# Hybrid attention, state-space and memory block with mixture-of-experts feed-forward

A Trainium2 kernel in Tile, and a series of changes to it. Each change is traced through the code, then its result is given.

The projections are a list of jobs cut into 70 quarters: SP loads weight halves into slots 7, 8 and 9, `split` makes F32R high and low parts in slots 10, 11 and 12, and `product` runs three matmuls per weight chunk and token half into PSUM. Between quarters `advance` steps the attention(), ssm() and memory() generators, always taking the ready one with the lowest cost count. Afterwards the router picks experts, and eight groups of four experts are dispatched by one-hot matmuls, with weights streamed through the slots in `RING` and sums kept in four `acc` banks. Slots in `GEN` are separate one-buffer tiles, the other slots are ranges of one arena tile. Tile adds the semaphores from the order in which the code emits reads and writes.

## The inputs

The reference program's inputs, by name, type and shape:

~~~text
x: float32 [1, 256, 1024]
mem: float32 [1, 256, 1024]
positions: int32 [1, 256]
g_mix: float32 [1, 1024]
g_mem: float32 [1, 1024]
w_in: float32 [1, 1024, 5060]
lam_re: float32 [1, 32, 64]
lam_im: float32 [1, 32, 64]
log_dt: float32 [1, 32]
b_re: float32 [1, 32, 64, 16]
b_im: float32 [1, 32, 64, 16]
c_re: float32 [1, 32, 16, 64]
c_im: float32 [1, 32, 16, 64]
d_skip: float32 [1, 512]
w_glu: float32 [1, 512, 512]
g_q: float32 [1, 64]
g_k: float32 [1, 64]
g_qm: float32 [1, 128]
g_km: float32 [1, 128]
w_mem_kv: float32 [1, 1024, 1024]
w_up_ssm: float32 [1, 512, 1024]
w_up_dsa: float32 [1, 512, 1024]
w_up_mem: float32 [1, 512, 1024]
w_out: float32 [1, 1024, 1024]
g_ffn: float32 [1, 1024]
w_group: float32 [1, 1024, 4]
b_group: float32 [1, 4]
w_expert: float32 [1, 1024, 32]
b_expert: float32 [1, 4, 8]
w_gate: float32 [1, 32, 1024, 512]
w_up: float32 [1, 32, 1024, 512]
w_down: float32 [1, 32, 512, 1024]
~~~

## The kernel

This version passes the check below. Parts that the changes do not touch are left out, as marked.

~~~python
from contextlib import ExitStack
import numpy as np
import concourse.bass as bass
import concourse.tile as tile
from concourse import mybir
from concourse._compat import with_exitstack
F32 = mybir.dt.float32
F32R = mybir.dt.float32r
BF16 = mybir.dt.bfloat16
I32 = mybir.dt.int32
I16 = mybir.dt.int16
U16 = mybir.dt.uint16
AF = mybir.ActivationFunctionType
ALU = mybir.AluOpType
AX = mybir.AxisListType
PSUM = bass.MemoryType.PSUM
D = 1024
T = 256
EPS = 1e-6
NE = 32
FF = 512
CAP = 32
TWO_PI = 6.283185307179586
PI_LO = 3.1415925
MAGIC = 12582912.0
CW1 = 6.28125
CW2 = float((np.array([TWO_PI - CW1], np.float32).view(np.uint32) & np.uint32(0xFFFFF000)).view(np.float32)[0])
CW3 = TWO_PI - CW1 - CW2
RSQRT_MAGIC = float(0x5F3759DF)
NEG = -3.0e38
MARK = -3.4e38
THR = -3.35e38
MS = 128.0 ** -0.5
SLOT = 2048
PAR = dict(b=[4.8], pg=(), pm=4, ml=3, a0=0.0, s0=0.0, m0=5.0, warm=9, warm2=5, warm3=[3, 1])
NSLOT = 25
GEN = (1, 2, 3, 4, 5, 6, 10, 11, 12, 13, 18, 24)
FIXED = [s for s in range(NSLOT) if s not in GEN]
def _offsets(widths):
    off, o = {}, 0
    for k, w in widths.items():
        off[k] = (o, o + w)
        o += w
    return off, o
_EARLY = dict(halfpi=1, mask4=4, dskip=4, lre=16, lim=16, ldt=16, inv=32, iota=256, ident=128, gq=64,
              gk=64, gqm=128, gkm=128)
_LATE = dict(gffn=8, gff=8, bias=36, wr=288, tri=128, ones=128)
E_OFF, E_END = _offsets(_EARLY)
L_OFF, L_END = _offsets(_LATE)
MISC = 7 * 256 - E_END - 16
@with_exitstack
def hybrid_kernel(ctx: ExitStack, tc: tile.TileContext, A: dict, out: bass.AP, dbg=None):
    nc = tc.nc
    dbg = dbg or {}
    V, G, S, PE, SP = nc.vector, nc.gpsimd, nc.scalar, nc.tensor, nc.sync
    def dump(name, ap):
        if name in dbg:
            SP.dma_start(dbg[name], ap)
    def dump_sum(name, hi, lo):
        if name in dbg:
            t = sl(23, 0, 1024, b=4, t=T)
            V.tensor_tensor(t, hi, lo, ALU.add)
            SP.dma_start(dbg[name], t)
    pool = ctx.enter_context(tc.tile_pool(name="pool", bufs=1))
    arena = pool.tile([128, len(FIXED), SLOT], F32, name="arena")
    cur = {}
    def new(s, dt=F32):
        if s in GEN:
            cur[s] = pool.tile([128, SLOT], dt, tag=f"s{s}", name=f"s{s}")
    early = pool.tile([128, E_END], F32, name="early")
    g8 = pool.tile([128, 2, 8], F32, name="g8")
    misc = pool.tile([128, MISC], F32, name="misc")
    used = [0]
    def mi(*shape):
        n = int(np.prod(shape))
        v = misc[:, used[0]:used[0] + n]
        used[0] += n
        assert used[0] <= MISC, used[0]
        return v if len(shape) == 1 else v.rearrange("p (a b) -> p a b", a=shape[0])
    def sl(s, off, n, /, **dims):
        v = (cur[s] if s in GEN else arena[:, FIXED.index(s)])[:, off:off + n]
        if dims:
            names = list(dims)
            v = v.rearrange("p (" + " ".join(names) + ") -> p " + " ".join(names), **{k: dims[k] for k in names[:-1]})
        return v
    def ec(k):
        return early[:, E_OFF[k][0]:E_OFF[k][1]]
    ident, iota, halfpi = ec("ident"), ec("iota"), ec("halfpi")
    pp = ExitStack()
    PJ = pp.enter_context(tc.tile_pool(name="PJ", bufs=3, space=PSUM))
    TP = pp.enter_context(tc.tile_pool(name="TP", bufs=1, space=PSUM))
    AT = pp.enter_context(tc.tile_pool(name="AT", bufs=4, space=PSUM))
    def pj():
        return PJ.tile([128, 512], F32, tag="pj", name="pj")
    def tp():
        return TP.tile([128, 512], F32, tag="tp", name="tp")
    def at():
        return AT.tile([128, 512], F32, tag="at", name="at")
# ... lines 99 to 104 left out
    mT = [sl(s, 0, 2048, k=8, t=T) for s in (3, 4)]
    xT_raw, mT_raw = sl(5, 0, 2048, k=8, t=T), sl(6, 0, 2048, k=8, t=T)
    RAW, SPL = (7, 8, 9), (10, 11, 12)
    places = {"gd": 5, "gm": 3, "gs": 4, "yd": 6, "ym": 13, "ys": 24, "ysp": 18}
    made = {}
    def gate(n):
        if "g" + n not in made:
            new(places["g" + n])
            made["g" + n] = sl(places["g" + n], 0, 2048, t=2, d=D)
        return made["g" + n]
    def pair_of(n):
        if n not in made:
            new(places[n], F32R)
            made[n] = [sl(places[n], 1024 * i, 1024, k=4, t=T) for i in range(2)]
        return made[n]
    toks = [sl(*at_, 1024, t=2, c=512) for at_ in ((0, 0), (0, 1024), (13, 1024))]
    qT, qiT = sl(14, 0, 1024, k=4, t=T), sl(14, 1024, 512, k=2, t=T)
    kbd = sl(14, 1536, 512)
    a_tok, kibd, sneg = sl(15, 0, 904, t=2, c=452), sl(15, 904, 512), sl(15, 1416, 512, t=2, s=T)
    kmT, qmT = sl(16, 0, 1024, k=4, t=T), sl(16, 1024, 1024, k=4, t=T)
    vm, uT = sl(17, 0, 1024, t=2, c=512), sl(17, 1024, 1024, k=4, t=T)
    lC, lAB = sl(18, 0, 1024).rearrange("p (g k h) -> p g k h", g=16, k=2), \
        sl(18, 1024, 1024).rearrange("p (q w s) -> p q w s", q=4, w=2)
    mem_tok = sl(22, 0, 2048, t=2, d=D)
    sms = [sl(22, 1024 * i, 1024, h=4, s=T) for i in range(2)]
    PTs = [sl(23, 1024 * i, 1024).rearrange("p (k h q) -> p k h q", k=2, h=4) for i in range(2)]
    caus, cneg = sl(24, 0, 512, t=2, s=T), sl(24, 512, 512, t=2, s=T)
    Zp = [sl(24, 1024 + 512 * i, 512).rearrange("p (g r h) -> p g r h", g=16, r=2) for i in range(2)]
    SP.dma_start(g8, A["g8"])
    SP.dma_start(xT_raw[:, 0:2], A["xT"][:, 0:2])
    warm = sl(24, 0, 512).bitcast(BF16)
    G.memset(warm, 0.0)
    S.activation(warm[:, 512:513], warm[:, 0:1], AF.Copy, scale=1.0)
    wps = at()
    for _ in range(PAR["warm"]):
        PE.matmul(wps, lhsT=warm[:, 0:128], rhs=warm[:, 0:512], start=True, stop=True)
    jobs = []
    quarters = []
    halves_q = []
    def job(name, lhs, srcs, w, evac):
        j = dict(name=name, lhs=lhs, srcs=srcs, w=w, evac=evac, kts=4 * len(srcs), w2={}, ps=None, done=False)
        jobs.append(j)
        for i in range(2 * len(srcs)):
            if i % 2 == 0:
                halves_q.append((j, i // 2))
            quarters.append((j, i, len(halves_q) - 1))
        return j
    nload = [0]
    def load_half(n):
        while nload[0] <= n and nload[0] < len(halves_q):
            j, i = halves_q[nload[0]]
            dst = sl(RAW[nload[0] % 3], 0, 4 * j["w"], k=4, w=j["w"])
            if nload[0] == 0:
                for k in range(0, 4, 2):
                    SP.dma_start(dst[:, k:k + 2], j["srcs"][i][:, k:k + 2])
                    if k == 0:
                        SP.dma_start(xT_raw[:, 2:4], A["xT"][:, 2:4])
            else:
                SP.dma_start(dst, j["srcs"][i])
            nload[0] += 1
    def split(q):
        if q >= len(quarters):
            return
        j, i, hc = quarters[q]
        load_half(hc)
        w = j["w"]
        src = sl(RAW[hc % 3], 2 * w * (i % 2), 2 * w)
        new(SPL[q % 3], F32R)
        hi, lo = (sl(SPL[q % 3], 1024 * n, 2 * w) for n in range(2))
        j["w2"][i] = [v.rearrange("p (k w) -> p k w", k=2) for v in (hi, lo)]
        S.copy(hi, src)
        (G if q % PAR['pm'] == PAR['pm'] - 1 else V).tensor_tensor(lo, src, hi, ALU.subtract)
        if i % 2 == 1:
            load_half(hc + 3)
    def product(q):
        j, i, _ = quarters[q]
        if j["ps"] is None:
            j["ps"] = [pj() for _ in range(2)]
        w = j["w"]
        hi, lo = j["w2"][i]
        lhs = j["lhs"]() if callable(j["lhs"]) else j["lhs"]
        last = 2 * i + 2 == j["kts"]
        for k, tt in [(k, tt) for tt in range(2) for k in range(2)] if last else \
                [(k, tt) for k in range(2) for tt in range(2)]:
                kt = 2 * i + k
                ps = j["ps"][tt][:, :w]
                lh, ll = (lhs[n][:, kt, tt * 128:tt * 128 + 128] for n in range(2))
                PE.matmul(ps, lhsT=lh, rhs=hi[:, k], start=kt == 0, stop=False)
                PE.matmul(ps, lhsT=lh, rhs=lo[:, k], start=False, stop=False)
                PE.matmul(ps, lhsT=ll, rhs=hi[:, k], start=False, stop=kt == j["kts"] - 1)
        if 2 * i + 2 == j["kts"]:
            for tt in range(2):
                j["evac"](tt, j["ps"][tt][:, :w])
            j["ps"] = None
            j["done"] = True
    rx, rm, rxh = mi(2), mi(2), mi(2)
    def scaled(dst, r):
        def ev(tt, ps):
            S.activation(dst[:, tt, :], ps, AF.Copy, scale=r[:, tt:tt + 1])
        return ev
    def gated(n, nh):
        def ev(tt, ps):
            S.activation(gate(n)[:, tt, 512 * nh:512 * nh + 512], ps, AF.Tanh, scale=rxh[:, tt:tt + 1])
        return ev
    def halves(ap):
        return [ap[:, 0:4, :], ap[:, 4:8, :]]
# ... lines 211 to 213 left out
    def merge(n, nh, first):
        def ev(tt, ps):
            gt = gate(n)[:, tt, 512 * nh:512 * nh + 512]
            m = mg[:, tt, 512 * nh:512 * nh + 512]
            if first:
                V.scalar_tensor_tensor(m, gt, 1.0, ps, ALU.add, ALU.mult)
            else:
                V.scalar_tensor_tensor(gt, gt, 1.0, ps, ALU.add, ALU.mult)
                (V if n == "s" else G).tensor_tensor(m, m, gt, ALU.add)
        return ev
    def glu_ev(tt, ps):
        S.activation(tg[:, tt, :], ps, AF.Tanh, scale=0.5)
    def out_ev(nh):
        def ev(tt, ps):
            xs = x_tok[:, tt, 512 * nh:512 * nh + 512]
            V.scalar_tensor_tensor(xs, ps, 0.5, xs, ALU.mult, ALU.add)
        return ev
    Ju = job("u", hT, halves(A["w_u"]), 512, scaled(toks[0], rx))
    Ja = job("a", hT, halves(A["w_a"]), 452, scaled(a_tok, rx))
    Jq = job("q", hT, halves(A["w_q"]), 512, scaled(toks[1], rx))
    Jkm = job("km", mT, halves(A["w_km"]), 512, scaled(toks[0], rm))
    Jvm = job("vm", mT, halves(A["w_vm"]), 512, scaled(vm, rm))
    Jqm = job("qm", hT, halves(A["w_qm"]), 512, scaled(toks[2], rx))
    def gates(n, b):
        return [job("g" + n, hT, halves(A["w_g"][2 * b + nh]), 512, gated(n, nh)) for nh in range(2)]
    def ups(n, b):
        return [job(n, lambda: pair_of("y" + n), [A["w_upb"][b, nh]], 512, merge(n, nh, n == "d")) for nh in range(2)]
    Jgd, Jgm = gates("d", 1), gates("m", 2)
    Jgs = gates("s", 0)
    Jd, Jm = ups("d", 1), ups("m", 2)
    Jglu = job("glu", lambda: pair_of("ysp"), [A["w_glu"]], 512, glu_ev)
    Js = ups("s", 0)
    Jo = [job("o", mgT, halves(A["w_o"][nh]), 512, out_ev(nh)) for nh in range(2)]
    load_half(0)
    SP.dma_start(xT_raw[:, 4:8], A["xT"][:, 4:8])
    load_half(1)
    SP.dma_start(x_tok, A["x"].rearrange("(t p) d -> p t d", p=128))
    SP.dma_start(early, A["early"])
    load_half(2)
    posr, posc = sl(23, 256, 256).bitcast(I32), sl(23, 512, 2).bitcast(I32)
    SP.dma_start(posr, A["pos_row"])
    SP.dma_start(posc, A["pos_col"])
    SP.dma_start(sl(21, 0, 1024), A["ssm_bc"])
    bre, bim, cre, cim = (sl(21, 256 * i, 256, g=16, h=16) for i in range(4))
    mem_there = dict(done=False)
    def load_memory():
        mem_there["done"] = True
        SP.dma_start(mT_raw, A["memT"])
        SP.dma_start(mem_tok, A["mem"].rearrange("(t p) d -> p t d", p=128))
    def split_T(dst, raw, g):
        for k in range(8):
            yield 0.4
            S.activation(dst[0][:, k], raw[:, k], AF.Copy, scale=g[:, k:k + 1])
            V.scalar_tensor_tensor(dst[1][:, k], raw[:, k], g[:, k:k + 1], dst[0][:, k], ALU.mult, ALU.subtract)
    junk = sl(23, 1536, 512).bitcast(BF16)
    def sumsq(dst, src):
        for tt in range(2):
            S.activation(junk, src[:, tt, :], AF.Square, accum_out=dst[:, tt:tt + 1])
    newton = mi(3, 16)
    newton_n = [0]
    def inv_sqrt(v, n):
        w = v.shape[1]
        b = newton_n[0] % 2
        newton_n[0] += 1
        h, y, t = (newton[:, i, 8 * b:8 * b + w] for i in range(3))
        V.tensor_scalar(v, v, 1.0 / n, EPS, ALU.mult, ALU.add)
        V.tensor_scalar(y.bitcast(I32), v.bitcast(I32), -0.5, RSQRT_MAGIC, ALU.mult, ALU.add)
        V.tensor_scalar_mul(h, v, -0.5)
        for i in range(3):
            V.tensor_tensor(t, y, y, ALU.mult)
            V.tensor_tensor(t, t, h, ALU.mult)
            V.scalar_tensor_tensor(v if i == 2 else y, t, 1.5, y, ALU.add, ALU.mult)
    for n_, _ in enumerate(split_T(hT, xT_raw, g8[:, 0])):
        if n_ in (1, 3):
            split(n_ // 2)
    sumsq(rx, x_tok)
    inv_sqrt(rx, D)
    V.tensor_scalar_mul(rxh, rx, 0.5)
    def reduce_angle(a, k):
        V.tensor_scalar(k, a, 1.0 / TWO_PI, MAGIC, ALU.mult, ALU.add)
        V.tensor_scalar(k, k, MAGIC, None, ALU.subtract)
        for c in (CW1, CW2, CW3):
            V.scalar_tensor_tensor(a, k, -c, a, ALU.mult, ALU.add)
        V.tensor_scalar(a, a, PI_LO, -PI_LO, ALU.min, ALU.max)
    turn, rdec = mi(16), mi(16)
    def ssm_params():
        sc = [sl(23, 520 + 16 * i, 16) for i in range(12)]
# ... lines 301 to 308 left out
        S.activation(thk, th, AF.Abs)
        S.activation(cth, thk, AF.Sin, scale=-1.0, bias=halfpi)
        V.tensor_scalar_mul(turn, th, 1.0 / TWO_PI)
        yield 1.0
        V.tensor_tensor(ar, rdec, cth, ALU.mult)
        V.tensor_scalar(ar, ar, 1.0, None, ALU.subtract)
        V.tensor_tensor(ai, rdec, sth, ALU.mult)
        V.tensor_tensor(nn, lre, lre, ALU.mult)
        V.tensor_tensor(t1, lim, lim, ALU.mult)
        V.tensor_tensor(nn, nn, t1, ALU.add)
        V.reciprocal(nn, nn)
        V.tensor_tensor(cr, lre, ar, ALU.mult)
        V.tensor_tensor(t1, lim, ai, ALU.mult)
# ... lines 322 to 351 left out
        def parts(src, n, o):
            r = src.bitcast(U16).rearrange("p (n two) -> p n two", two=2)
            s = src.bitcast(I16).rearrange("p (n two) -> p n two", two=2)
            lo, hi = sl(13, o, n), sl(13, o + n, n)
            V.tensor_copy(lo, r[:, :, 0])
            V.tensor_copy(hi, s[:, :, 1])
            return lo, hi
# ... lines 359 to 391 left out
    def rope(dst, src, tab, tt, nh, tmp):
        C, Sn = tab[0][:, tt, :], tab[1][:, tt, :]
        t = tmp.rearrange("p (h d) -> p h d", d=64)[:, :nh, :]
        Sb = [Sn[:, 32 * i:32 * i + 32].unsqueeze(1).to_broadcast([128, nh, 32]) for i in range(2)]
        V.tensor_tensor(t[:, :, 0:32], src[:, :, 32:64], Sb[0], ALU.mult)
        V.tensor_tensor(t[:, :, 32:64], src[:, :, 0:32], Sb[1], ALU.mult)
        V.tensor_tensor(dst, src, C.unsqueeze(1).to_broadcast([128, nh, 64]), ALU.mult)
        V.tensor_tensor(dst, dst, t, ALU.add)
    hst = mi(16)
    def head_rms(src, nh, dh, sq, slot, gb=None):
        sq = sq.rearrange("p (h d) -> p h d", d=dh)[:, :nh, :]
        st = hst[:, 8 * slot:8 * slot + nh]
        S.activation(sq, src, AF.Square)
        V.tensor_reduce(st, sq, AX.X, ALU.add)
        inv_sqrt(st, dh)
        V.tensor_tensor(src, src, st.unsqueeze(2).to_broadcast([128, nh, dh]), ALU.mult)
        if gb is not None:
            G.tensor_tensor(src, src, gb.unsqueeze(1).to_broadcast([128, nh, dh]), ALU.mult)
    def cols(tt):
        return slice(tt * 128, tt * 128 + 128)
    def transposed(src, n, ps=None):
        ps = tp() if ps is None else ps
        for j in range(n):
            PE.transpose(ps[:, 128 * j:128 * j + 128], src[:, 128 * j:128 * j + 128], ident)
        return ps
# ... lines 417 to 419 left out
    def tables(hb):
        b = hbuf[hb % 2]
        m, k = b["v"]
        for j in range(2):
            g = 2 * hb + j
            G.tensor_scalar(k[:, j], iota, turn[:, g:g + 1], MAGIC, ALU.mult, ALU.add)
            G.tensor_scalar_mul(m[:, j], iota, turn[:, g:g + 1])
        G.tensor_scalar(k, k, 1.0, -MAGIC, ALU.mult, ALU.add)
        G.tensor_tensor(m, m, k, ALU.subtract)
        S.activation(b["st"], m, AF.Sin, scale=6.283185)
        S.activation(b["ct"], m, AF.Abs)
        S.activation(b["ct"], b["ct"], AF.Sin, scale=-6.283185, bias=halfpi)
    def ssm():
# ... lines 433 to 440 left out
        for hb in range(8):
# ... lines 442 to 452 left out
            RE, IM = at(), at()
# ... lines 454 to 457 left out
            RE, IM = (p.rearrange("p (j t) -> p j t", j=2) for p in (RE, IM))
# ... lines 459 to 498 left out
        for tt in range(2):
# ... lines 500 to 502 left out
            hi, lo = (v[:, :, cols(tt)] for v in pair_of("ys"))
            S.activation(hi, u, AF.Copy, scale=0.5)
            V.scalar_tensor_tensor(lo, u, 0.5, hi, ALU.mult, ALU.subtract)
        dump_sum("ysT", *pair_of("ys"))
        yield 2.4
    mx, ssum = mi(16), mi(16)
    nmx_n = [0]
    def softmax(sm, m, scale):
        s4 = ssum[:, 4 * (nmx_n[0] % 4):4 * (nmx_n[0] % 4) + 4]
        nmx_n[0] += 1
        V.tensor_scalar_mul(m, m, -scale)
        for j in range(4):
            S.activation(sm[:, j, :], sm[:, j, :], AF.Exp, bias=m[:, j:j + 1], scale=scale, accum_out=s4[:, j:j + 1])
        V.reciprocal(s4, s4)
        for j in range(4):
            (G if j in PAR['pg'] else V).tensor_scalar_mul(sm[:, j, :], sm[:, j, :], s4[:, j:j + 1])
    def p_transposed(sm, PT):
        for kt in range(2):
            ps = tp()
            for j in range(4):
                PE.transpose(ps[:, 128 * j:128 * j + 128], sm[:, j, kt * 128:kt * 128 + 128], ident)
            S.copy(PT[:, kt], ps.rearrange("p (b t) -> p b t", b=4))
    def y_split(n, h, c, ps):
        hi, lo = (v[:, h, c] for v in pair_of("y" + n))
        S.copy(hi, ps)
        V.tensor_tensor(lo, ps, hi, ALU.subtract)
    def attention():
        yield from positions()
        G.memset(kbd, 0.0)
        G.memset(kibd, 0.0)
        yield Ja
        for tt in range(2):
# ... lines 535 to 547 left out
            for o in range(2):
                h = slice(64 * o, 64 * o + 64)
                S.copy(kibd[h, 256 * o + 128 * tt:256 * o + 128 * tt + 128], ps[h, 256:384])
                S.copy(kbd[h, 256 * o + 128 * tt:256 * o + 128 * tt + 128], ps[h, 384:512])
            yield 0.4
        iscs = []
        for tt in range(2):
            r = sms[tt]
            for hp in range(2):
                ps = at()
                PE.matmul(ps, lhsT=qiT[:, hp, cols(tt)], rhs=kibd, start=True, stop=True)
                S.activation(r[:, 2 * hp:2 * hp + 2, :].rearrange("p h s -> p (h s)"), ps, AF.Relu)
            wi = hst[:, 8 * tt:8 * tt + 4]
# ... lines 561 to 626 left out
        PT = sl(23, 0, 2048).rearrange("p (k h q) -> p k h q", k=2, h=4)
        for tt in range(2):
            sm, m = sms[tt], mx[:, 8 + 4 * tt:12 + 4 * tt]
            for h2 in range(2):
                ps = at()
                for i in range(2):
                    PE.matmul(ps[:, 256 * i:256 * i + 256], lhsT=qmT[:, 2 * h2 + i, cols(tt)], rhs=kmT[:, 2 * h2 + i, :],
                              start=True, stop=True)
                pv = ps.rearrange("p (h s) -> p h s", h=2)
                V.tensor_reduce(m[:, 2 * h2:2 * h2 + 2], pv, AX.X, ALU.max)
                S.copy(sm[:, 2 * h2:2 * h2 + 2, :], pv)
                yield 0.6
            softmax(sm, m, MS)
            yield 0.5
            p_transposed(sm, PT[:, :, :, cols(tt)])
            yield 0.1
        for h2 in range(2):
            ps = at().rearrange("p (h t) -> p h t", h=2)
            for i in range(2):
                h = 2 * h2 + i
                for kt in range(2):
                    PE.matmul(ps[:, i, :], lhsT=vm[:, kt, 128 * h:128 * h + 128], rhs=PT[:, kt, h, :], start=kt == 0,
                              stop=kt == 1)
            y_split("m", slice(2 * h2, 2 * h2 + 2), slice(0, T), ps)
            yield 0.6
        dump_sum("ymT", *pair_of("ym"))
    def memory():
        sumsq(rm, mem_tok)
        inv_sqrt(rm, D)
        yield from split_T(mT, mT_raw, g8[:, 1])
    def merged_T(nh):
        if not mgT:
            for s_ in (5, 6):
                new(s_, F32R)
                mgT.append(sl(s_, 0, 2048, k=8, t=T))
        for tt in range(2):
            ps = transposed(mg[:, tt, 512 * nh:512 * nh + 512], 4).rearrange("p (b t) -> p b t", b=4)
            o = [mgT[n][:, 4 * nh:4 * nh + 4, cols(tt)] for n in range(2)]
            S.copy(o[0], ps)
            V.tensor_tensor(o[1], ps, o[0], ALU.subtract)
    gens = [[attention(), PAR['a0'], None], [ssm(), PAR['s0'], None], [memory(), PAR['m0'], mem_there]]
    def advance(budget):
        while budget > 0:
            ready = [g for g in gens if g[2] is None or g[2]["done"]]
            if not ready:
                return
            g = min(ready, key=lambda g: g[1])
            try:
                r = next(g[0])
            except StopIteration:
                gens.remove(g)
                continue
            if isinstance(r, dict):
                g[2] = r
            else:
                g[1] += r
                g[2] = None
                budget -= r
    def drain(gen_done):
        while any(g[0] is gen_done for g in gens):
            n = len(gens)
            advance(0.1)
            if len(gens) == n and all(g[2] is not None and not g[2]["done"] for g in gens):
                return
    nq = len(quarters)
    RING = (15, 23, 1, 2, 13, 3, 19, 20, 21, 18, 4, 24, RAW[nq // 2 % 3], 16, RAW[(nq // 2 + 1) % 3],
            RAW[(nq // 2 + 2) % 3]) + tuple(SPL[(nq + i) % 3] for i in range(3)) + (5, 6)
    def chunks(src, by_columns=False):
        g, u = (src(n).rearrange("(p k) f -> p k f", k=8) for n in ("w_gate", "w_up"))
        d = src("w_down").rearrange("(h b p) d -> p h b d", h=2, b=2)
        dc = src("w_down").rearrange("(f p) d -> p f d", p=128)
        return [v[:, 4 * i:4 * i + 4, :] for i in range(2) for v in (g, u)] + \
            ([dc[:, :, 512 * i:512 * i + 512] for i in range(2)] if by_columns else [d[:, i] for i in range(2)])
    allc = [c for e in range(NE) for c in chunks(lambda n: A[n][e], e == NE - 1)]
    fed = [0]
    chunk_at = {}
    def place(n):
        s = RING[n % len(RING)]
        new(s)
        chunk_at[n] = sl(s, 0, SLOT)
        return chunk_at[n]
    def feed(upto):
        while fed[0] < min(upto, len(allc)):
            c = allc[fed[0]]
            dst = place(fed[0]).rearrange("p (k w) -> p k w", k=c.shape[1])
            SP.dma_start(dst, c)
            fed[0] += 1
    late = sl(14, 0, L_END)
    def lc(k):
        return late[:, L_OFF[k][0]:L_OFF[k][1]]
    att, stt, mmt = (g[0] for g in gens)
    x_back = [False]
    def finish(gen):
        while True:
            g = next((g for g in gens if g[0] is gen), None)
            if g is None or (g[2] is not None and not g[2]["done"]):
                return
            try:
                r = next(gen)
            except StopIteration:
                gens.remove(g)
                return
            g[2] = r if isinstance(r, dict) else None
    x2T = sl(22, 0, 2048, k=8, t=T)
    def x2_T(nh):
        for tt in range(2):
            ps = transposed(x_tok[:, tt, 512 * nh:512 * nh + 512], 4, at()).rearrange("p (b t) -> p b t", b=4)
            (S.copy if tt else V.tensor_copy)(x2T[:, 4 * nh:4 * nh + 4, cols(tt)], ps)
    ssq4 = mi(4)
    def x2_half(nh):
        x2_T(nh)
        for tt in range(2):
            S.activation(sl(17, 0, 512), x_tok[:, tt, 512 * nh:512 * nh + 512], AF.Square,
                         accum_out=ssq4[:, 2 * nh + tt:2 * nh + tt + 1])
    def logits(nh):
        for tt in range(2):
            for kt in range(4 * nh, 4 * nh + 4):
                PE.matmul(lps[tt], lhsT=x2T[:, kt, cols(tt)], rhs=wr[:, kt, :], start=kt == 0, stop=kt == 7)
    for q in range(len(quarters)):
# ... lines 746 to 748 left out
        if j is Jd[0] and i == 0:
            finish(att)
            SP.dma_start(x_tok, A["x"].rearrange("(t p) d -> p t d", p=128))
            SP.dma_start(late, A["late"])
            wr = lc("wr").rearrange("p (k w) -> p k w", k=8)
            tri, ones = (lc(n_).bitcast(BF16)[:, 0:128] for n_ in ("tri", "ones"))
            for n_, v in (("tri", tri), ("ones", ones)):
                t_ = sl(14, 1216, 128)
                G.tensor_copy(t_, lc(n_))
                G.tensor_copy(v, t_)
            G.tensor_tensor(wr, wr, lc("gffn").unsqueeze(2).to_broadcast([128, 8, 36]), ALU.mult)
        if j is Jglu and i == 0 or j is Js[0] and i == 0:
            finish(stt)
        if j is Jo[0] and i == 2:
            merged_T(1)
            feed(14)
        split(q + 2)
        if q == PAR["ml"]:
            load_memory()
        product(q)
        if gens:
            advance(PAR['b'][min(q // 8, len(PAR['b']) - 1)] - (0 if q % PAR['pm'] == PAR['pm'] - 1 else 1.13))
        if j is Js[1] and i == 0:
            merged_T(0)
        if j is Jo[1] and i == 1:
            x2_half(0)
        if j is Jo[1] and i == 2:
            lps = [at()[:, 0:36] for _ in range(2)]
            logits(0)
        for jj, n in ((Jd[1], 4), (Jglu, 9), (Js[0], 10), (Jo[0], 12)):
            if j is jj and i == 0:
                feed(n)
        for before, n in ((7, 13), (5, 15), (3, 17), (2, 18), (1, 19)):
            if q == nq - before:
                feed(n)
    feed(21)
    dump("x2", x_tok)
    rto = [600]
    def rt(*shape):
        n = 2 * int(np.prod(shape, initial=1))
        v = sl(14, rto[0], n)
        rto[0] += n
        assert rto[0] <= 1152
        if not shape:
            return v
        names = ["t", "a", "b"][:1 + len(shape)]
        return v.rearrange("p (" + " ".join(names) + ") -> p " + " ".join(names), t=2,
                           **({"a": shape[0]} if len(shape) > 1 else {}))
    r2, lgp, lst, mk = rt(), rt(16), rt(8), rt(16)
    elr, lst2, mke = rt(32), rt(8), rt(32)
# ... lines 799 to 801 left out
    logits(1)
    V.tensor_tensor(r2, ssq4[:, 0:2], ssq4[:, 2:4], ALU.add)
    inv_sqrt(r2, D)
    for tt in range(2):
        V.scalar_tensor_tensor(lgp[:, tt, 0:4], lps[tt][:, 0:4], r2[:, tt:tt + 1], lc("bias")[:, 0:4], ALU.mult, ALU.add)
        V.scalar_tensor_tensor(elr[:, tt], lps[tt][:, 4:36], r2[:, tt:tt + 1], lc("bias")[:, 4:36], ALU.mult, ALU.add)
    def b_(t, n):
        return t.unsqueeze(2).to_broadcast([128, t.shape[1], n])
    wps = at()
    for _ in range(PAR["warm2"]):
        PE.matmul(wps[0:16, 0:256], lhsT=lgp[:, 0, :], rhs=iota, start=True, stop=True)
    gl, el = lgp[:, :, 0:4], elr.rearrange("p t (g e) -> p t g e", g=4)
    pen, top = rt(4), rt(8)
# ... lines 815 to 825 left out
    asg = sl(14, 1152, 32).bitcast(BF16).rearrange("p (t e) -> p t e", t=2)
    V.tensor_scalar(asg, mke, THR, None, ALU.is_le)
    pps = tp()[:, 0:64].rearrange("p (t e) -> p t e", t=2)
    PE.matmul(pps[:, 0, :], lhsT=tri, rhs=asg[:, 0, :], start=True, stop=True)
# ... lines 830 to 858 left out
    ACC = ctx.enter_context(tc.tile_pool(name="ACC", bufs=1, space=PSUM))
    W4 = ctx.enter_context(tc.tile_pool(name="W4", bufs=4, space=PSUM))
    acc = [[ACC.tile([128, 512], F32, tag=f"acc{tt}{nh}", name=f"acc{tt}{nh}") for nh in range(2)] for tt in range(2)]
    gff = mi(8)
    V.tensor_copy(gff, lc("gff"))
    def w4():
        return W4.tile([128, 512], F32, tag="w4", name="w4")
    Dm, Cm = (sl(14, 1216 + 256 * i, 256).rearrange("p (t e s) -> p t e s", t=2, e=4) for i in range(2))
    Df, Cf = (v.rearrange("p t e s -> p t (e s)") for v in (Dm, Cm))
    Y = sl(22, 0, 1024)
    def one_hot(dst, col, fac):
        for tt in range(2):
            G.tensor_scalar(dst[:, tt, :], iota[:, 0:CAP], col[:, tt:tt + 1], fac[:, tt:tt + 1], ALU.is_equal, ALU.mult)
    def turned(n):
        ps = w4()[:, 0:256].rearrange("p (t q) -> p t q", t=2)
        for tt in range(2):
            PE.transpose(ps[:, tt, :], Cf[:, tt, :], ident)
        CT = sl(14, 256 * n, 256, t=2, q=128)
        V.tensor_copy(CT, ps)
        return CT
    def combine(CT, y, n, nh, start=False, stop=False):
        for tt in range(2):
            PE.matmul(acc[tt][nh], lhsT=CT[0:n, tt, :], rhs=y[0:n], start=start, stop=stop)
    def group(n, e0, weights, done, first=False, last=False, extra=False):
# ... lines 883 to 885 left out
        def weights_of(j):
            if j not in wts:
                wts[j] = weights(j)
            return wts[j]
        def dispatch(half):
            xg = w4().rearrange("p (k s) -> p k s", k=4)
            for k in range(4):
                for tt in range(2):
                    PE.matmul(xg[:, k, :], lhsT=x_tok[:, tt, 4 * half + k::8], rhs=Df[:, tt, :], start=tt == 0,
                              stop=tt == 1)
            for k in range(0, 4, 2):
                h = slice(4 * half + k, 4 * half + k + 2)
                V.tensor_tensor(xe[:, h], xg[:, k:k + 2], b_(gff[:, h], 128), ALU.mult)
        def gate_up(j, gu, half):
            wt = weights_of(j)
            for kt in range(4 * half, 4 * half + 4):
                for q in range(4):
                    w = wt[2 * (kt // 4) + q // 2].rearrange("p (k w) -> p k w", k=4)
                    PE.matmul(gu[32 * q:32 * q + 32, :], lhsT=xe[:, kt, 32 * j:32 * j + 32],
                              rhs=w[:, kt % 4, 256 * (q % 2):256 * (q % 2) + 256], start=kt == 0, stop=kt == 7,
                              tile_position=(0, 32 * q))
            done(j, 2 * half + 2)
# ... lines 908 to 919 left out
        CT = turned(b)
        if last:
            V.tensor_copy(Cm[:, :, 0:3], Cm[:, :, 3:4].to_broadcast([128, 2, 3, CAP]))
            CTL = turned(1 - b)
        for j in range(4):
            jb = j % 2
            wt = weights_of(j)
            if j == 0:
                gu = gu0
            else:
                gu = w4()[:, 0:256]
                for half in range(2):
                    gate_up(j, gu, half)
                    if last and j == 3 and half == 0:
                        for nh in range(2):
                            a = slice(512 * nh, 512 * nh + 512)
                            combine(CT, Y[:, a], 96, nh)
                    if last and j == 3:
                        wps = w4()
                        for _ in range(PAR["warm3"][half]):
                            PE.matmul(wps, lhsT=ident, rhs=wt[2 * half + 1][:, 0:512], start=True, stop=True)
            sg, hid = sl(22, 1024 + 256 * jb, 256), sl(22, 1536 + 256 * jb, 256)[0:64]
            S.activation(sg[64:128, :], gu[0:64, :], AF.Silu)
# ... lines 943 to 948 left out
            if last and j == 2:
                for nh in range(2):
                    a = slice(512 * nh, 512 * nh + 512)
                    for tt in range(2):
                        PE.matmul(acc[tt][nh], lhsT=ident, rhs=x_tok[:, tt, a], start=False, stop=False)
            if last and j == 3:
                ys = []
                for c in range(2):
                    wc = wt[4 + c].rearrange("p (f d) -> p f d", f=4)
                    ys.append(sl(17, 1024 * (1 - b) + 512 * c, 512))
                    for i in range(2):
                        dn = w4()[:, 0:256]
                        for f in range(4):
                            h, kb = f // 2, f % 2
                            PE.matmul(dn[32 * f:32 * f + 32, :], lhsT=hd[:, kb, 32 * h:32 * h + 32],
                                      rhs=wc[:, f, 256 * i:256 * i + 256], start=True, stop=True,
                                      tile_position=(0, 32 * f))
                        (S.copy if i else V.tensor_copy)(ys[c][:, 256 * i:256 * i + 256], dn)
                    combine(CTL, ys[c], 128, c, stop=True)
                for c in range(2):
                    a = slice(512 * c, 512 * c + 512)
                    for tt in range(2):
                        (S.copy if tt else V.tensor_copy)(res[:, tt, a], acc[tt][c])
                        (nc.scalar if tt else SP).dma_start(out[128 * tt:128 * tt + 128, a], res[:, tt, a])
                return
            dn = w4()[:, 0:256]
            for c in range(2):
                w = wt[4 + c].rearrange("p (b d) -> p b d", b=2)
                for kb in range(2):
                    for q in range(4):
                        PE.matmul(dn[32 * q:32 * q + 32, :], lhsT=hd[:, kb, 32 * c:32 * c + 32],
                                  rhs=w[:, kb, 256 * q:256 * q + 256], start=c + kb == 0, stop=c + kb == 2,
                                  tile_position=(0, 32 * q))
                done(j, 5 + c)
            for q in range(4):
                (S.copy if q % 2 else V.tensor_copy)(Y[32 * j:32 * j + 32, 256 * q:256 * q + 256],
                                                     dn[32 * q:32 * q + 32, :])
        for nh in range(2):
            a = slice(512 * nh, 512 * nh + 512)
            combine(CT, Y[:, a], 128, nh, start=first or extra, stop=extra)
        if extra:
# ... lines 990 to 993 left out
    def late_weights(e0, j):
        ws = []
        for i, c in enumerate(chunks(lambda n: A[n][bass.ds(e0 + j, 1)].rearrange("o a b -> (o a) b"))):
            s_ = SPARE[i]
            new(s_)
            ws.append(sl(s_, 0, SLOT))
            SP.dma_start(ws[-1].rearrange("p (k w) -> p k w", k=c.shape[1]), c)
        return ws
    for g in range(8):
        if g == 7:
            SPARE = [RING[n % len(RING)] for n in range(len(allc) - len(RING), len(allc) - len(RING) + 7)]
# ... lines 1005 to 1010 left out
    with tc.For_i(0, rounds, 1):
        with tc.For_i(0, NE, 4) as e0:
            rot = sl(14, 512, 72).rearrange("p (t e) -> p t e", t=2)
            for k, t in enumerate((slot, cw)):
                V.tensor_copy(rot[:, :, 0:32], t)
                V.tensor_scalar(rot[:, :, 32:36], t[:, :, 0:4], -float(CAP) if k == 0 else 0.0, None, ALU.add)
                V.tensor_copy(t, rot[:, :, 4:36])
            group(0, 28, lambda j: late_weights(e0, j), lambda j, i: None, extra=True)
# ... lines 1019 to 1022 left out
    def rows8(m):
        return np.ascontiguousarray(m.reshape(128, 8, -1))
    def tiles(m):
        return np.ascontiguousarray(m.reshape(-1, 128, m.shape[1]).transpose(1, 0, 2))
    def rep(v):
        return np.broadcast_to(v.reshape(1, -1), (128, v.size))
    def pairs(m):
        m = m.reshape(16, 2, *m.shape[1:])
        return np.moveaxis(m, 0, 2).reshape(128, 16, *m.shape[3:])
# ... lines 1032 to 1064 left out
def kernel(**inputs):
    import concourse.bacc as bacc
    from concourse.bass_utils import run_bass_kernel_spmd
    arrays = layout(**inputs)
    nc = bacc.Bacc("TRN2", target_bir_lowering=False, num_devices=1)
    aps = {n: nc.dram_tensor(n, a.shape, mybir.dt.from_np(a.dtype), kind="ExternalInput").ap()
           for n, a in arrays.items()}
    out = nc.dram_tensor("out_0_dram", (T, D), F32, kind="ExternalOutput").ap()
    with tile.TileContext(nc, schedule_with_timeline_sim=True) as tc:
        hybrid_kernel(tc, aps, out)
    r = run_bass_kernel_spmd(nc, [arrays], core_ids=[0])
    return np.asarray(r.results[0]["out_0_dram"]).reshape(1, T, D)
~~~

## The check

Each version is built for the chip and then run in the instruction-level simulator with its race detector on. The run must end, and the outputs must be finite and agree with the reference within bounds. A version can fail by a data race (a PSUM bank conflict among them), a semaphore race, a deadlock, NaN or inf, wrong values, a read of memory that it has not written, or a refusal by the build. The simulator fills memory that was never written with NaN and refuses most reads of bytes that still belong to an earlier tile. Tile gives a tile its slot at its first write; tiles of one tag take their slots in the order in which the code first writes them, while other ready work may be reordered; a deadlock over slots is found when the kernel is built.

## Change 1, to the kernel above

This one passes the check and is taken as given; some later changes start from it.

~~~diff
--- before.py
+++ after.py
@@ -26,13 +26,12 @@
 CW1 = 6.28125
 CW2 = float((np.array([TWO_PI - CW1], np.float32).view(np.uint32) & np.uint32(0xFFFFF000)).view(np.float32)[0])
 CW3 = TWO_PI - CW1 - CW2
-RSQRT_MAGIC = float(0x5F3759DF)
 NEG = -3.0e38
 MARK = -3.4e38
 THR = -3.35e38
 MS = 128.0 ** -0.5
 SLOT = 2048
-PAR = dict(b=[4.8], pg=(), pm=4, ml=3, a0=0.0, s0=0.0, m0=5.0, warm=9, warm2=5, warm3=[3, 1])
+PAR = dict(b=[4.4], pm=4, a0=0.0, s0=0.0, m0=5.0, warm=12, warm2=5, warm3=[3, 1])
 NSLOT = 25
 GEN = (1, 2, 3, 4, 5, 6, 10, 11, 12, 13, 18, 24)
 FIXED = [s for s in range(NSLOT) if s not in GEN]
@@ -131,10 +130,9 @@
     caus, cneg = sl(24, 0, 512, t=2, s=T), sl(24, 512, 512, t=2, s=T)
     Zp = [sl(24, 1024 + 512 * i, 512).rearrange("p (g r h) -> p g r h", g=16, r=2) for i in range(2)]
     SP.dma_start(g8, A["g8"])
-    SP.dma_start(xT_raw[:, 0:2], A["xT"][:, 0:2])
+    SP.dma_start(xT_raw[:, 0:4], A["xT"][:, 0:4])
     warm = sl(24, 0, 512).bitcast(BF16)
     G.memset(warm, 0.0)
-    S.activation(warm[:, 512:513], warm[:, 0:1], AF.Copy, scale=1.0)
     wps = at()
     for _ in range(PAR["warm"]):
         PE.matmul(wps, lhsT=warm[:, 0:128], rhs=warm[:, 0:512], start=True, stop=True)
@@ -157,8 +155,6 @@
             if nload[0] == 0:
                 for k in range(0, 4, 2):
                     SP.dma_start(dst[:, k:k + 2], j["srcs"][i][:, k:k + 2])
-                    if k == 0:
-                        SP.dma_start(xT_raw[:, 2:4], A["xT"][:, 2:4])
             else:
                 SP.dma_start(dst, j["srcs"][i])
             nload[0] += 1
@@ -247,19 +243,16 @@
     load_half(0)
     SP.dma_start(xT_raw[:, 4:8], A["xT"][:, 4:8])
     load_half(1)
+    SP.dma_start(early, A["early"])
     SP.dma_start(x_tok, A["x"].rearrange("(t p) d -> p t d", p=128))
-    SP.dma_start(early, A["early"])
+    posr, posc = sl(23, 256, 256).bitcast(I32), sl(23, 512, 2).bitcast(I32)
+    SP.dma_start(sl(21, 0, 1024), A["ssm_bc"])
     load_half(2)
-    posr, posc = sl(23, 256, 256).bitcast(I32), sl(23, 512, 2).bitcast(I32)
     SP.dma_start(posr, A["pos_row"])
     SP.dma_start(posc, A["pos_col"])
-    SP.dma_start(sl(21, 0, 1024), A["ssm_bc"])
     bre, bim, cre, cim = (sl(21, 256 * i, 256, g=16, h=16) for i in range(4))
-    mem_there = dict(done=False)
-    def load_memory():
-        mem_there["done"] = True
-        SP.dma_start(mT_raw, A["memT"])
-        SP.dma_start(mem_tok, A["mem"].rearrange("(t p) d -> p t d", p=128))
+    SP.dma_start(mT_raw, A["memT"])
+    SP.dma_start(mem_tok, A["mem"].rearrange("(t p) d -> p t d", p=128))
     def split_T(dst, raw, g):
         for k in range(8):
             yield 0.4
@@ -269,20 +262,10 @@
     def sumsq(dst, src):
         for tt in range(2):
             S.activation(junk, src[:, tt, :], AF.Square, accum_out=dst[:, tt:tt + 1])
-    newton = mi(3, 16)
-    newton_n = [0]
     def inv_sqrt(v, n):
-        w = v.shape[1]
-        b = newton_n[0] % 2
-        newton_n[0] += 1
-        h, y, t = (newton[:, i, 8 * b:8 * b + w] for i in range(3))
         V.tensor_scalar(v, v, 1.0 / n, EPS, ALU.mult, ALU.add)
-        V.tensor_scalar(y.bitcast(I32), v.bitcast(I32), -0.5, RSQRT_MAGIC, ALU.mult, ALU.add)
-        V.tensor_scalar_mul(h, v, -0.5)
-        for i in range(3):
-            V.tensor_tensor(t, y, y, ALU.mult)
-            V.tensor_tensor(t, t, h, ALU.mult)
-            V.scalar_tensor_tensor(v if i == 2 else y, t, 1.5, y, ALU.add, ALU.mult)
+        S.activation(v, v, AF.Sqrt)
+        V.reciprocal(v, v)
     for n_, _ in enumerate(split_T(hT, xT_raw, g8[:, 0])):
         if n_ in (1, 3):
             split(n_ // 2)
@@ -515,7 +498,7 @@
             S.activation(sm[:, j, :], sm[:, j, :], AF.Exp, bias=m[:, j:j + 1], scale=scale, accum_out=s4[:, j:j + 1])
         V.reciprocal(s4, s4)
         for j in range(4):
-            (G if j in PAR['pg'] else V).tensor_scalar_mul(sm[:, j, :], sm[:, j, :], s4[:, j:j + 1])
+            (G if j % 2 else V).tensor_scalar_mul(sm[:, j, :], sm[:, j, :], s4[:, j:j + 1])
     def p_transposed(sm, PT):
         for kt in range(2):
             ps = tp()
@@ -664,7 +647,7 @@
             o = [mgT[n][:, 4 * nh:4 * nh + 4, cols(tt)] for n in range(2)]
             S.copy(o[0], ps)
             V.tensor_tensor(o[1], ps, o[0], ALU.subtract)
-    gens = [[attention(), PAR['a0'], None], [ssm(), PAR['s0'], None], [memory(), PAR['m0'], mem_there]]
+    gens = [[attention(), PAR['a0'], None], [ssm(), PAR['s0'], None], [memory(), PAR['m0'], None]]
     def advance(budget):
         while budget > 0:
             ready = [g for g in gens if g[2] is None or g[2]["done"]]
@@ -763,8 +746,6 @@
             merged_T(1)
             feed(14)
         split(q + 2)
-        if q == PAR["ml"]:
-            load_memory()
         product(q)
         if gens:
             advance(PAR['b'][min(q // 8, len(PAR['b']) - 1)] - (0 if q % PAR['pm'] == PAR['pm'] - 1 else 1.13))
@@ -775,6 +756,7 @@
         if j is Jo[1] and i == 2:
             lps = [at()[:, 0:36] for _ in range(2)]
             logits(0)
+            S.activation(rx[:, 0:1], ssq4[:, 1:2], AF.Sqrt)
         for jj, n in ((Jd[1], 4), (Jglu, 9), (Js[0], 10), (Jo[0], 12)):
             if j is jj and i == 0:
                 feed(n)
@@ -964,6 +946,8 @@
                                       rhs=wc[:, f, 256 * i:256 * i + 256], start=True, stop=True,
                                       tile_position=(0, 32 * f))
                         (S.copy if i else V.tensor_copy)(ys[c][:, 256 * i:256 * i + 256], dn)
+                for c in range(2):
+                    a = slice(512 * c, 512 * c + 512)
                     combine(CTL, ys[c], 128, c, stop=True)
                 for c in range(2):
                     a = slice(512 * c, 512 * c + 512)
~~~

## Change 2, to the kernel above

~~~diff
--- before.py
+++ after.py
@@ -269,20 +269,10 @@
     def sumsq(dst, src):
         for tt in range(2):
             S.activation(junk, src[:, tt, :], AF.Square, accum_out=dst[:, tt:tt + 1])
-    newton = mi(3, 16)
-    newton_n = [0]
     def inv_sqrt(v, n):
-        w = v.shape[1]
-        b = newton_n[0] % 2
-        newton_n[0] += 1
-        h, y, t = (newton[:, i, 8 * b:8 * b + w] for i in range(3))
         V.tensor_scalar(v, v, 1.0 / n, EPS, ALU.mult, ALU.add)
-        V.tensor_scalar(y.bitcast(I32), v.bitcast(I32), -0.5, RSQRT_MAGIC, ALU.mult, ALU.add)
-        V.tensor_scalar_mul(h, v, -0.5)
-        for i in range(3):
-            V.tensor_tensor(t, y, y, ALU.mult)
-            V.tensor_tensor(t, t, h, ALU.mult)
-            V.scalar_tensor_tensor(v if i == 2 else y, t, 1.5, y, ALU.add, ALU.mult)
+        S.activation(v, v, AF.Sqrt)
+        V.reciprocal(v, v)
     for n_, _ in enumerate(split_T(hT, xT_raw, g8[:, 0])):
         if n_ in (1, 3):
             split(n_ // 2)
~~~

The change replaces the three Newton steps of inv_sqrt and their newton scratch with a ScalarE Sqrt written in place on v, followed by a VectorE reciprocal. Two things are to be checked: whether the result left in v stays within the bounds at every call of inv_sqrt, and whether the in-place passes over v are ordered across both engines and nothing else depends on newton or its place in misc.

The printed calls pass `rx`, `rm`, `st` and `r2`, each a sum of squares. The first `V.tensor_scalar` turns it into v / n + 1e-6, which is positive. The deleted steps iterated y · (1.5 − 0.5 · v · y²), which converges to one over the root of v; Sqrt followed by `V.reciprocal` computes that same function. The Trainium skill's page "ScalarE: Activation LUTs" gives a measured Sqrt error of at most 58 ULP over [1, 2), which is 58 × 2^-23, near 7e-6 relative. A positive input gives a finite root and a finite reciprocal, so the result keeps its meaning at these calls.

The three passes are VectorE, ScalarE, VectorE on the same columns of `v`. Each reads what the one before wrote, so Tile puts a semaphore wait at both engine crossings, and each pass reads and writes the same element. `newton` took 3 × 16 = 48 columns of `misc`. `mi` hands out consecutive ranges from `used[0]`, so later views move down by 48 together, stay disjoint, and end further below `MISC`.

Verdict: it passes the check.

Result: the version passed the check.

## Change 3, on top of change 1

~~~diff
--- before.py
+++ after.py
@@ -756,7 +756,6 @@
         if j is Jo[1] and i == 2:
             lps = [at()[:, 0:36] for _ in range(2)]
             logits(0)
-            S.activation(rx[:, 0:1], ssq4[:, 1:2], AF.Sqrt)
         for jj, n in ((Jd[1], 4), (Jglu, 9), (Js[0], 10), (Jo[0], 12)):
             if j is jj and i == 0:
                 feed(n)
@@ -946,8 +945,6 @@
                                       rhs=wc[:, f, 256 * i:256 * i + 256], start=True, stop=True,
                                       tile_position=(0, 32 * f))
                         (S.copy if i else V.tensor_copy)(ys[c][:, 256 * i:256 * i + 256], dn)
-                for c in range(2):
-                    a = slice(512 * c, 512 * c + 512)
                     combine(CTL, ys[c], 128, c, stop=True)
                 for c in range(2):
                     a = slice(512 * c, 512 * c + 512)
~~~

The change removes the Sqrt activation that wrote rx[:, 0:1] after logits(0), and issues each final combine of CTL with ys[c] right after that half's copies. Two things are to be checked: whether each combine reads ys[c] only after both of its column halves are written, and whether nothing after logits(0) depends on the value that the removed activation left in rx.

The inner `for i in range(2)` fills `ys[c]` in two parts: VectorE copies columns 0:256 at i = 0, ScalarE copies 256:512 at i = 1. The `combine(CTL, ys[c], 128, c, stop=True)` line stands outside that loop and inside `for c`, so it is emitted after both copies, and its two matmuls wait on both engines. The two `ys` ranges start 512 columns apart in slot 17, so the copies for c = 1 touch nothing that the first combine reads. Between the combines, TensorE writes `dn` tiles with `start=True`. The Trainium skill's page "PSUM — Partial Sum Buffer" confines that clearing to the bank written; each `acc` tile fills its own 2 KiB bank, so its sum survives. The combines read complete data.

The removed activation read `ssq4[:, 1:2]` and wrote only `rx[:, 0:1]`. The evacuations that scale by `rx` belong to Ju, Ja, Jq and Jqm, quarters 0 to 23, against quarter 68 here. `r2` is formed from `ssq4`, which the activation never changed. Its value fed none of these.

Verdict: it passes the check.

Result: the version passed the check.

## Change 4, to the kernel above

~~~diff
--- before.py
+++ after.py
@@ -131,10 +131,9 @@
     caus, cneg = sl(24, 0, 512, t=2, s=T), sl(24, 512, 512, t=2, s=T)
     Zp = [sl(24, 1024 + 512 * i, 512).rearrange("p (g r h) -> p g r h", g=16, r=2) for i in range(2)]
     SP.dma_start(g8, A["g8"])
-    SP.dma_start(xT_raw[:, 0:2], A["xT"][:, 0:2])
+    SP.dma_start(xT_raw[:, 0:4], A["xT"][:, 0:4])
     warm = sl(24, 0, 512).bitcast(BF16)
     G.memset(warm, 0.0)
-    S.activation(warm[:, 512:513], warm[:, 0:1], AF.Copy, scale=1.0)
     wps = at()
     for _ in range(PAR["warm"]):
         PE.matmul(wps, lhsT=warm[:, 0:128], rhs=warm[:, 0:512], start=True, stop=True)
~~~

The change widens the first xT_raw load to chunks 0:4, keeps the 2:4 load inside load_half, and drops the activation that wrote column 512 of warm. Two things are to be checked: whether the two DMAs that write xT_raw[:, 2:4] are ordered with each other and before the reads in split_T, and whether no instruction reads warm[:, 512:513] before another write.

Chunks 2 and 3 of `xT_raw` are columns 512:1024 of slot 5, 2048 bytes per partition. The first load now writes them as part of 0:4, and `load_half(0)` writes them again from `A["xT"][:, 2:4]`. The Trainium skill's page "DMA: Bandwidth & Descriptors" says that one queue does not order two DMAs, but here the second overwrites bytes of the first inside one tile, so Tile makes it wait for the first one's semaphore. Both carry the same source values. `split_T(hT, xT_raw, g8[:, 0])` is emitted after these loads and the 4:8 load, so its ScalarE and VectorE reads wait for them, and all eight chunks are written. Order and content hold.

`warm` views 512 fp32 words as 1024 bf16 columns, and `G.memset(warm, 0.0)` fills all of them. The deleted activation copied column 0, a zero, with scale 1.0 into column 512, which already held zero. The warm-up matmuls read columns 0:128 and 0:512 only, and wait for the memset. The bytes at column 512 are the same without the copy.

Verdict: it passes the check.

Result: the version passed the check.

## Change 5, on top of change 1

~~~diff
--- before.py
+++ after.py
@@ -155,6 +155,8 @@
             if nload[0] == 0:
                 for k in range(0, 4, 2):
                     SP.dma_start(dst[:, k:k + 2], j["srcs"][i][:, k:k + 2])
+                    if k == 0:
+                        SP.dma_start(xT_raw[:, 2:4], A["xT"][:, 2:4])
             else:
                 SP.dma_start(dst, j["srcs"][i])
             nload[0] += 1
~~~

The change adds to load_half, between the two DMAs of the first half, a DMA of A["xT"][:, 2:4] into xT_raw[:, 2:4], which the initial 0:4 load also writes. Two things are to be checked: whether split_T reads chunks 2 and 3 only after both loads have landed, and whether the two overlapping writes to xT_raw[:, 2:4] are ordered and leave the same bytes.

`load_half` enters its `nload[0] == 0` branch once, from `load_half(0)` in setup, and the new line runs only at `k == 0`, so one extra DMA is issued. It stands ahead of `for n_, _ in enumerate(split_T(hT, xT_raw, g8[:, 0])):`. The reads of `raw[:, 2]` and `raw[:, 3]` on ScalarE and VectorE therefore come after the 0:4 load and the 2:4 load in code order, and Tile holds them until the DMA semaphores show that the data has landed. The 4:8 load supplies the other four chunks. The reads see finished loads.

The bytes written twice are columns 512:1024 of the slot 5 tile. The 0:4 load is emitted right after `g8`, and the new one comes behind it as a second write to the same tile, so Tile records a write-after-write dependency and SP issues it only after the first has completed. Both take chunks 2 and 3 from `A["xT"]`, an input that the kernel only reads. The second write is ordered and stores the same values.

Verdict: it passes the check.

Result: the version passed the check.

## Change 6, on top of change 1

~~~diff
--- before.py
+++ after.py
@@ -130,9 +130,10 @@
     caus, cneg = sl(24, 0, 512, t=2, s=T), sl(24, 512, 512, t=2, s=T)
     Zp = [sl(24, 1024 + 512 * i, 512).rearrange("p (g r h) -> p g r h", g=16, r=2) for i in range(2)]
     SP.dma_start(g8, A["g8"])
-    SP.dma_start(xT_raw[:, 0:4], A["xT"][:, 0:4])
+    SP.dma_start(xT_raw[:, 0:2], A["xT"][:, 0:2])
     warm = sl(24, 0, 512).bitcast(BF16)
     G.memset(warm, 0.0)
+    S.activation(warm[:, 512:513], warm[:, 0:1], AF.Copy, scale=1.0)
     wps = at()
     for _ in range(PAR["warm"]):
         PE.matmul(wps, lhsT=warm[:, 0:128], rhs=warm[:, 0:512], start=True, stop=True)
~~~

The change narrows the first xT_raw load from chunks 0:4 to 0:2 and adds a ScalarE copy from warm[:, 0:1] to warm[:, 512:513] after the memset. Two things are to be checked: whether the added copy reads only bytes that the memset has written and stays clear of the warm-up matmul operands, and whether every chunk of xT_raw that split_T reads is written by some DMA.

`G.memset(warm, 0.0)` fills all 1024 bf16 columns of `warm`, and the added activation reads column 0 behind it, so the two are ordered as write and read. It writes column 512, while the warm-up matmuls read 0:128 and 0:512, which end at column 511. The copy is clean.

In the version it starts from, `xT_raw` has two loads: the first one, and `xT_raw[:, 4:8]` after `load_half(0)`. `load_half` there issues only weight DMAs. With the first load cut to 0:2, the loads bring chunks 0, 1, 4, 5, 6 and 7, six of eight. `split_T(hT, xT_raw, g8[:, 0])` runs k from 0 to 7. Its steps for k = 0 and 1 are covered; at k = 2 `S.activation(dst[0][:, k], raw[:, k], AF.Copy, scale=g[:, k:k + 1])` reads columns 512:768 of slot 5, which neither DMA has written. No wait can help, since there is no writer to wait for. A chip would feed leftover bytes into `hT` and every projection made from it.

Verdict: it reads memory that it has not written, or goes out of bounds.

Result: the version read memory that it had not written, or went out of bounds.

~~~text
RuntimeError: Attempt to read data for sbuf tensor s5_75 (id: 14) accessed memory that's uninitialized
~~~
